# Four-layer conditioned network with gMLP, latent-attention and HGRN mixers

A Trainium2 kernel in Tile, and a series of changes to it. Each change is traced through the code, then its result is given.

The kernel walks a stage list of four mixers, each followed by a feed-forward stage, over an activation `x` that stays in SBUF as eight chunks of 128 features by 256 tokens. `unit()` streams weight blocks through `raw` tiles, splits each into a high and a low F32R part on the Scalar and Vector engines, and `mm3` sums three Tensor-engine products into PSUM. Conditioning vectors are computed alongside in small pieces by `ada_tensor` and `ada_vector`, and `need` runs all that a stage depends on before the stage uses it. Tiles come from tagged pools with a few slots each. Tile derives the semaphores from traced reads and writes, and `tc.issue_after` adds edges for issue order.

## The inputs

The reference program's inputs, by name, type and shape:

~~~text
x: float32 [1, 256, 1024]
c: float32 [1, 1024]
positions: int32 [1, 256]
ada_w: float32 [4, 1024, 6144]
ada_b: float32 [4, 6144]
mix_norm_g: float32 [4, 1024]
ffn_norm_g: float32 [4, 1024]
gm_w_in: float32 [2, 1024, 4096]
gm_ln_g: float32 [2, 2048]
gm_ln_b: float32 [2, 2048]
gm_w_s: float32 [2, 8, 128, 128]
gm_b_s: float32 [2, 8, 128]
gm_w_out: float32 [2, 2048, 1024]
mla_w_a: float32 [1, 1024, 448]
mla_q_norm_g: float32 [1, 256]
mla_kv_norm_g: float32 [1, 128]
mla_w_qb: float32 [1, 256, 1536]
mla_w_kvb: float32 [1, 128, 2048]
mla_w_o: float32 [1, 1024, 1024]
hg_lb: float32 [4, 1024]
hg_w_in: float32 [1, 1024, 4096]
hg_norm_g: float32 [1, 128]
hg_w_o: float32 [1, 1024, 1024]
ff_w_up: float32 [4, 1024, 5632]
ff_conv_w: float32 [4, 3, 5632]
ff_conv_b: float32 [4, 5632]
ff_w_down: float32 [4, 2816, 1024]
final_g: float32 [1024]
~~~

## The kernel

This version passes the check below. Parts that the changes do not touch are left out, as marked.

~~~python
import contextlib
import math
from contextlib import ExitStack
import numpy as np
import concourse.bass as bass
from concourse import mybir
F32 = mybir.dt.float32
F32R = mybir.dt.float32r
I32 = mybir.dt.int32
U8 = mybir.dt.uint8
AF = mybir.ActivationFunctionType
ALU = mybir.AluOpType
AX = mybir.AxisListType
PSUM = bass.MemoryType.PSUM
D = 1024
S = 256
L = 4
P = 128
KC = D // P
EPS = 1e-6
NF = 22
GI = 2048
NRAW = 5
GAPS = [3, 0, 5, 4, 7, 3, 4, 0]
GAPW = 7
GAPBIG = 4
LAST = 2
GCH = 6
KOUT = 1
VVAT = (1, 1)
ESACT = 1
OUTS = ((0, 0, 4), (0, 4, 4), (1, 0, 4), (1, 4, 4))
CONVAT = (3,)
SQACT = [3, 7]
WARM = 12
FIRST = "a0 d v0 a1 a2 d v1 a3 v2 a4 d v3 a5 v4 a6 d v5 a7 v6 p v7"
DMA_AHEAD = 1
LAG = 2
OLAG = 1
ROPE = 1
MLA_ADA = 6
HGF = 2
HGO = "o0 o1 s0 a0 o2 s1 a1 n0 o3 s2 n1 w0 s3 n2 w1 n3 w2 w3"
STLAG = 3
ADA_P = [(0, 5), (1, 2), (1, 3), (2, 4), (2, 5), (3, 1), (3, 3), (3, 4), (3, 5)]
ADA_D = [(0, 2), (0, 3), (0, 4), (1, 0), (1, 1), (1, 4), (1, 5), (2, 0), (2, 1), (2, 2), (2, 3), (3, 0), (3, 2)]
RATE = {("mix", 0): (0.05, 0.4), ("u", 0): (0.1, 0.9), ("go", 0): (0.35, 0.7), ("up", 0): (0.05, 0.05),
        ("dn", 0): (0.0, 0.8), ("mix", 1): (1.85, 0.6), ("up", 1): (0.05, 0.2), ("dn", 1): (0.0, 0.85),
        ("mix", 2): (0.05, 0.4), ("lev", 2): (0.9, 0.25), ("hout", 2): (0.25, 1.05), ("up", 2): (0.0, 0.15),
        ("dn", 2): (0.1, 1.0), ("mix", 3): (0.1, 1.6), ("u", 3): (0.05, 1.5), ("go", 3): (0.2, 1.25),
        ("up", 3): (0.35, 0.0), ("dn", 3): (0.0, 0.7)}
MAGIC = 12582912.0
TWO_PI = 2.0 * math.pi
_COLS = {}
_n = 0
for _name, _w in (("mix_g", 32), ("ada_b", 192), ("ffn_g", 32), ("final_g", 8), ("qg", 2), ("kvg", 1),
                  ("gmlb", 32), ("lb", 32), ("hgn", 1)):
    _COLS[_name] = _n
    _n += _w
NPRM = _n
def col(name, i=0):
    return _COLS[name] + i
def consts():
# ... lines 64 to 66 left out
    c["sel"] = sel
    c["ident"] = np.eye(P, dtype=np.float32)
    p = np.arange(P) % 32
    t = np.arange(32)
# ... lines 71 to 80 left out
def build(ctx, tc, A, out, stages=None):
    nc = tc.nc
    pe, act, dve, pool = nc.tensor, nc.scalar, nc.vector, nc.gpsimd
    if stages is None:
        stages = [(k, l) for l in range(L) for k in ("mix", "ffn")] + [("fin", 0)]
    one = ctx.enter_context(tc.tile_pool(name="one", bufs=1))
    wp = ctx.enter_context(tc.tile_pool(name="wp", bufs=1))
    tp = ctx.enter_context(tc.tile_pool(name="tp", bufs=1))
    pp = ctx.enter_context(tc.tile_pool(name="pp", bufs=1, space=PSUM))
    def big(name, shape=(P, 2048), dt=F32):
        return tp.tile(list(shape), dt, tag="big", name=name, bufs=10)
    def t1(name, w=256, dt=F32):
        return tp.tile([P, w], dt, tag="t1", name=name, bufs=6)
    def t2(name, shape=(P, 512), dt=F32):
        return tp.tile(list(shape), dt, tag="t2", name=name, bufs=3)
    def sm(name, w, dt=F32):
        return tp.tile([P, w], dt, tag="sm", name=name, bufs=6)
    def acc(name, shape=(P, 512)):
        return pp.tile(list(shape), F32, tag="acc", name=name, bufs=4)
    def misc(name, shape=(P, 512)):
        return pp.tile(list(shape), F32, tag="misc", name=name, bufs=3)
    x = one.tile([P, KC, S], F32, name="x")
    prm = one.tile([P, NPRM], F32, name="prm")
    for i in range(2):
        nc.sync.dma_start(x[:, 4 * i : 4 * i + 4, :], A["x"][:, 4 * i : 4 * i + 4, :])
    cin = one.tile([P, 8], F32, name="cin")
    nc.scalar.dma_start(cin[:], A["c"])
    n0, n1 = _COLS["ada_b"] + 48, _COLS["lb"]
    nc.scalar.dma_start(prm[:, :n0], A["prm"][:, :n0])
    sel = one.tile([P, 4], F32, name="sel")
    nc.scalar.dma_start(sel[:], A["sel"])
    ident = one.tile([P, P], F32, name="ident")
    gmask = one.tile([P, 6, 32], U8, name="gmask")
    freq = one.tile([P, 2], F32, name="freq")
    def late_consts():
        with tc.issue_after(state["lastdma"]):
            nc.sync.dma_start(prm[:, n1:], A["prm"][:, n1:])
            nc.sync.dma_start(ident[:], A["ident"])
            nc.sync.dma_start(freq[:], A["freq"])
            gm32 = t1("gm32", 192, I32)
            nc.sync.dma_start(gm32[:], A["gmask"].rearrange("p a b -> p (a b)"))
        dve.tensor_copy(gmask[:], gm32[:].rearrange("p (a b) -> p a b", a=6))
    onesw = one.tile([P, P], F32, name="ones")
    pool.memset(onesw[:], 1.0)
    ones = onesw[:, 0:32]
    epsc = one.tile([P, 1], F32, name="epsc")
    pool.memset(epsc[:], EPS)
    cact = one.tile([P, 8], F32, name="cact")
    act.activation(cact[:], cin[:], AF.Silu)
    def crep(kc):
        return cact[:, kc : kc + 1].broadcast_to([P, 32])
    cbc = one.tile([P, D], F32, name="cbc")
    def late_c():
        with tc.issue_after(state["lastdma"]):
            nc.sync.dma_start(cbc[:], A["cb"])
        act.activation(cbc[:], cbc[:], AF.Silu)
    plan = []
    def want(aps):
        plan.extend(aps)
    state = {"dma": 0, "conv": 0, "use": 0, "ahead": 2, "chain": (), "left": 99, "tag": "raw", "p": 0.0, "d": 0.0, "gap": 0, "rate": {"p": 0.0, "d": 0.0}}
    raws = []
    ready = []
    halves = []
    def dma_next():
        ap, n = plan[state["dma"]]
        raw = wp.tile([P, 2048], F32, tag="raw", name=f"raw{state['dma']}", bufs=NRAW)
        state["dma"] += 1
        if state["dma"] == 1:
            nc.sync.dma_start(raw[:, :1024], ap[:, :1024])
            raw_, ap = raw[:, 1024:], ap[:, 1024:]
        else:
            raw_ = raw[:, :n]
        i = nc.sync.dma_start(raw_, ap)
        state["lastdma"] = getattr(i, "ins", i)
        raws.append((raw, n))
    def conv_half():
        if not halves:
            if state["dma"] == state["conv"]:
                if state["dma"] == len(plan):
                    return
                dma_next()
            raw, n = raws.pop(0)
            ready.append([])
            halves.extend((raw, o, min(1024, n - o), state["conv"]) for o in range(0, n, 1024))
            state["conv"] += 1
        raw, o, w, n = halves.pop(0)
        wh = wp.tile([P, 1024], F32R, tag="wh", name=f"wh{n}_{o}", bufs=5)
        wl = wp.tile([P, 1024], F32R, tag="wl", name=f"wl{n}_{o}", bufs=5)
        with contextlib.ExitStack() as es:
            for ins in state["chain"]:
                es.enter_context(tc.issue_after(ins))
            act.copy(wh[:, :w], raw[:, o : o + w])
            i = dve.tensor_tensor(wl[:, :w], raw[:, o : o + w], wh[:, :w].bitcast(F32), op=ALU.subtract)
            state["sub"] = getattr(i, "ins", i)
        ready[-1].append((wh, wl))
    def unit(ahead=None, more=DMA_AHEAD):
        u = state["use"]
        ahead = state["ahead"] if ahead is None else ahead
        while state["dma"] < min(len(plan), u + ahead + (more if u else 0)):
            dma_next()
        while state["conv"] < min(len(plan), u + ahead) or halves:
            conv_half()
        state["use"] += 1
        r = ready.pop(0)
        pacing()
        return r
    def pace(kind, l, left=None, tag=None):
        state["rate"] = dict(zip("pd", RATE[kind, l]))
        state["gap"] = GAPS[2 * l + (kind in ("up", "dn"))]
        if left is not None:
            state["left"] = left
        if tag is not None:
            state["tag"] = tag
    def hl(parts, o, n):
        i, r = divmod(o, 1024)
        return parts[i][0][:, r : r + n], parts[i][1][:, r : r + n]
    def mm3(ps, lh, ll, rh, rl, start, stop):
        pe.matmul(ps, lh, rh, start=start, stop=False)
        pe.matmul(ps, lh, rl, start=False, stop=False)
        i = pe.matmul(ps, ll, rh, start=False, stop=stop)
        state["mm"] = getattr(i, "ins", i)
        return i
    mod = one.tile([P, L, 48], F32, name="mod")
    amul = one.tile([P, L, 2, 8], F32, name="amul")
    gate = one.tile([P, L, 2, 8], F32, name="gate")
    def mod_post(l, b0, n):
        part, c = divmod(b0, 8)
        m = mod[:, l, b0 : b0 + n]
        if part in (1, 4):
            name = "mix_g" if part == 1 else "ffn_g"
            g = prm[:, col(name, l * 8 + c) : col(name, l * 8 + c) + n]
            dve.scalar_tensor_tensor(amul[:, l, part // 4, c : c + n], m, 1.0, g, op0=ALU.add, op1=ALU.mult)
        elif part in (2, 5):
            dve.tensor_scalar_add(gate[:, l, part // 5, c : c + n], m, 1.0)
    def mod_store(l, b0, n, ps):
        tr = t1("adat", 32 * n)
        dve.transpose(tr[:], ps)
        c0 = col("ada_b", l * 48 + b0)
        dve.tensor_tensor(mod[:, l, b0 : b0 + n], tr[:].rearrange("p (b i) -> p b i", i=32)[:, :, 0], prm[:, c0 : c0 + n], op=ALU.add)
        mod_post(l, b0, n)
    late = []
    pend = [None, None]
    adaps = pp.tile([P, 2, 256], F32, tag="ada", name="adaps", bufs=1)
    def ada_tile(name, shape):
        if state["tag"] == "big":
            return big(name, shape)
        return wp.tile(list(shape), F32, tag="raw", name=name, bufs=NRAW)
    def ada_tensor(l, u):
        def load(i):
            raw = ada_tile(f"adaw{l}_{u}_{i}", (P, 2, 4, 256))
            nc.sync.dma_start(raw[:].rearrange("p a b c -> p (a b c)"), A["adap"][ADA_P.index((l, u)), i])
            def run():
                h = ADA_P.index((l, u)) % 2
                ps = adaps[:, h, :]
                if i == 0 and pend[h] in late:
                    late.remove(pend[h])
                    pend[h][1]()
                for k in range(2):
                    kc = 2 * i + k
                    for j in range(4):
                        pe.matmul(ps[32 * j : 32 * j + 32, :], crep(kc), raw[:, k, j, :], start=kc == 0, stop=kc == KC - 1,
                                  tile_position=(0, 32 * j))
                if i == 3:
                    pend[h] = (state["use"], lambda: mod_store(l, 8 * u, 8, ps), (l, u))
                    late.append(pend[h])
            return run
        return [lambda i=i: load(i) for i in range(4)]
    def ada_vector(l, u):
        def load(i):
            raw = ada_tile(f"adaw{l}_{u}_{i}", (P, 2, D))
            nc.sync.dma_start(raw[:].rearrange("p a b -> p (a b)"), A["adad"][ADA_D.index((l, u)), i])
            def run():
                for e in range(2):
                    b = 8 * u + 2 * i + e
                    c0 = col("ada_b", l * 48 + b)
                    dve.tensor_tensor_reduce(raw[:, e, :], raw[:, e, :], cbc[:], 1.0, prm[:, c0 : c0 + 1], ALU.mult, ALU.add,
                                             mod[:, l, b : b + 1])
                if i == 3:
                    mod_post(l, 8 * u, 8)
            return run
        return [lambda i=i: load(i) for i in range(4)]
    firsts = {}
    def ada_first(l, c):
        raw = wp.tile([P, KC, 4, 64], F32, tag="raw", name=f"adaf{c}", bufs=NRAW)
        nc.sync.dma_start(raw[:].rearrange("p a b c -> p (a b c)"), A["ada0"][l, c])
        ps = misc(f"adaf{c}", (P, 64))
        with contextlib.ExitStack() as es:
            if "pe" in firsts:
                es.enter_context(tc.issue_after(firsts["pe"]))
            for kc in range(KC):
                for j in range(4):
                    i = pe.matmul(ps[32 * j : 32 * j + 32, :], crep(kc), raw[:, kc, j, :], start=kc == 0, stop=kc == KC - 1,
                                  tile_position=(0, 32 * j))
            firsts["pe"] = getattr(i, "ins", i)
        firsts[c] = ps
    def first_store(l, c):
        tr = t1(f"adaft{c}", 64)
        dve.transpose(tr[:], firsts[c][:])
        for e in range(2):
            b = 8 * e + c
            dve.tensor_tensor(mod[:, l, b : b + 1], tr[:, 32 * e : 32 * e + 1], prm[:, col("ada_b", l * 48 + b) : col("ada_b", l * 48 + b) + 1],
                              op=ALU.add)
        mod_post(l, 8 + c, 1)
    todo = {"p": [], "d": []}
    loaded = {"p": [], "d": []}
    owner = {"p": [], "d": []}
    def ada_load(m):
        if todo[m]:
            loaded[m].append((state["use"], todo[m].pop(0)(), state["tag"] == "big"))
    def ada_run(m):
        if not loaded[m]:
            ada_load(m)
        if loaded[m]:
            loaded[m].pop(0)[1]()
            owner[m].pop(0)
    def flush(upto=None, mid=0):
        for e in list(late):
            if e[0] - mid < state["use"] if upto is None else e[2] <= upto:
                late.remove(e)
                e[1]()
    def need(l, u):
        for m in "pd":
            while owner[m] and min(owner[m]) <= (l, u):
                ada_run(m)
        flush((l, u))
# ... lines 306 to 322 left out
    def stat_add(ps, sq, first, last):
        for j in range(4):
            pe.matmul(ps[32 * j : 32 * j + 32, :64], ones, sq[:, 64 * j : 64 * j + 64], start=first, stop=last,
                      tile_position=(0, 32 * j))
    def stat_new(name):
        return misc(name, (P, 64))
    def rms_bc(ps, n, name, pieces=1):
        sd = sm(f"sd{name}", 64)
        i0 = act.activation(sd[:], ps[:], AF.Sqrt, bias=epsc[:], scale=1.0 / n)
        rs = sm(f"rs{name}", 64)
        i1 = dve.reciprocal(rs[:], sd[:])
        state["chain"] = (getattr(i0, "ins", i0), getattr(i1, "ins", i1))
        bc = [misc(f"bc{name}", (P, S // pieces)) for i in range(pieces)]
        for j in range(4):
            i, o = divmod(64 * j, S // pieces)
            pe.matmul(bc[i][:, o : o + 64], sel[:, j : j + 1].broadcast_to([P, P]), rs[:], start=True, stop=True)
        return bc[0] if pieces == 1 else bc
# ... lines 340 to 354 left out
    hh = one.tile([P, KC, S], F32R, name="hh")
    hlo = one.tile([P, KC, S], F32R, name="hlo")
    def modulate_chunk(l, which, c, bc):
        b = 24 * which + c
        sh = mod[:, l, b : b + 1]
        t = t1("nt")
        dve.scalar_tensor_tensor(t[:], x[:, c, :], amul[:, l, which, c : c + 1], bc, op0=ALU.mult, op1=ALU.mult)
        act.activation(hh[:, c, :], t[:], AF.Identity, bias=sh)
        dve.scalar_tensor_tensor(hlo[:, c, :], t[:], sh, hh[:, c, :].bitcast(F32), op0=ALU.add, op1=ALU.subtract)
    def modulated(l, which):
        bc = rms_bc(cur["st"], D, f"n{l}{which}")
        while loaded["p"]:
            ada_run("p")
        need(l, 1 + 3 * which)
        for c in range(KC):
            modulate_chunk(l, which, c, bc[:])
            if c in CONVAT:
                conv_half()
    def residual(l, which, c, ps):
        need(l, 2 + 3 * which)
        dve.scalar_tensor_tensor(x[:, c, :], ps, gate[:, l, which, c : c + 1], x[:, c, :], op0=ALU.mult, op1=ALU.add)
        square_chunk(c)
    def split(h, lo, src):
        act.copy(h, src)
        dve.tensor_tensor(lo, src, h.bitcast(F32), op=ALU.subtract)
    def pair(name, apart):
        if apart:
            return [acc(f"{name}a", (P, S))[:], misc(f"{name}b", (P, S))[:]]
        t = acc(name, (P, 2, S))
        return [t[:, 0, :], t[:, 1, :]]
    def hilo(name, n):
        t = [[], []]
        for i in range((n + 7) // 8):
            for e in range(2):
                t[e].append(big(f"{name}{'hl'[e]}{i}", (P, 8, S), F32R))
        def view(e):
            def at_(c, w=1):
                v = t[e][c // 8]
                return v[:, c % 8, :] if w == 1 else v[:, c % 8 : c % 8 + w, :]
            return at_
        return view(0), view(1)
    def proj_pair(src_h, src_l, nk, name, outer=False):
        w = unit()
        ps = acc(name, (P, 2, S))
        if outer:
            for k in range(nk):
                for g in range(2):
                    a, b = hl(w, (g * nk + k) * P, P)
                    mm3(ps[:, g, :], a, b, src_h(k), src_l(k), k == 0 and g == 0, k == nk - 1 and g == 1)
            return ps
        for g in range(2):
            for k in range(nk):
                a, b = hl(w, (g * nk + k) * P, P)
                mm3(ps[:, g, :], a, b, src_h(k), src_l(k), k == 0, k == nk - 1)
            if g == 0:
                flush(mid=1)
        return ps
# ... lines 412 to 425 left out
    def proj_tok_first(name, sink, start=None):
        ps = [acc(f"{name}{i}") for i in range(4)]
        def chunk(kc):
            if kc % 2 == 0:
                firsts["w"] = unit(1, 0) if start else unit(2)
            with contextlib.ExitStack() as es:
                if start and kc < KC - 1:
                    es.enter_context(tc.issue_after(firsts["pe"]))
                for b in range(2):
                    a, bl = hl(firsts["w"], (kc % 2) * 1024 + b * 512, 512)
                    for t in range(2):
                        mm3(ps[2 * b + t][:], hh[:, kc, t * P : t * P + P], hlo[:, kc, t * P : t * P + P], a, bl, kc == 0, kc == KC - 1)
            firsts["pe"] = state["mm"]
# ... lines 439 to 447 left out
    def gmlp_units(j):
        want([(A["gmv"][j, i], 2048) for i in range(8)])
        want([(A["gmu"][j, i], 2048) for i in range(8)])
        want([(A["gmo"][j, i], 2048) for i in range(8)])
    def gmlp(l, j, start=None):
        v = [big(f"v{t}") for t in range(2)]
        sums = sm("vsum", 8)
        def sink(b, t, ps):
            i = act.activation(v[t][:, 512 * b : 512 * b + 512], ps[:], AF.Gelu_apprx_tanh, accum_out=sums[:, 4 * t + b : 4 * t + b + 1])
            state["gelu"] = getattr(i, "ins", i)
# ... lines 458 to 463 left out
        def squares(q):
            for t in range(2):
                jk = t2("jk")
                act.activation(jk[:], v[t][:, 512 * q : 512 * q + 512], AF.Square, bias=nsh[:, t : t + 1],
                               accum_out=ss[:, 4 * t + q : 4 * t + q + 1])
        dve.tensor_reduce(nsh[:], sums[:].rearrange("p (t q) -> p t q", t=2)[:, :, 0:3], axis=AX.X, op=ALU.add)
        dve.tensor_scalar_mul(nsh[:], nsh[:], -4.0 / (3 * GI))
        for q in range(3):
            squares(q)
        Gb = big("Gb")
        nc.scalar.dma_start(Gb[0:1, :], A["gmg"][j : j + 1])
        pool.partition_broadcast(Gb[:], Gb[0:1, :])
        wr = big("ws", (P, 2, 8, P))
        ws = wr[:, 0]
        rsum = wr[:, 1]
        nc.scalar.dma_start(ws, A["gmws"][j])
        bs = big("bs", (P, 8, P))
        bsf = bs[:].rearrange("p g t -> p (g t)")
        nc.scalar.dma_start(bsf[0:1, :], A["gmbs"][j : j + 1])
        pool.partition_broadcast(bsf, bsf[0:1, :])
        proj_tok(4, "v", sink, 3)
        pool.affine_select(ws, ws, pattern=[[0, 8], [1, P]], compare_op=ALU.is_ge, fill=0.0, base=0,
                           channel_multiplier=-1)
        for h in range(2):
            ps = misc("rsum")
            pe.matmul(ps[:], onesw[:], wr[:, 0, 4 * h : 4 * h + 4, :].rearrange("p g t -> p (g t)"), start=True, stop=True)
            act.copy(rsum[:, 4 * h : 4 * h + 4, :].rearrange("p g t -> p (g t)"), ps[:])
        wsp = big("wsp", (P, 2, 8, P))
        mu = sm("mu", 2)
        nmu = sm("nmu", 2)
        var = sm("var", 2)
        rs = sm("vrs", 2)
        dve.tensor_reduce(mu[:], sums[:].rearrange("p (t q) -> p t q", t=2), axis=AX.X, op=ALU.add)
        dve.tensor_scalar_mul(nmu[:], mu[:], -1.0 / GI)
        with tc.issue_after(state["gelu"]):
            warm = act.activation(sm("warm", 1)[:], epsc[:], AF.Sqrt)
        squares(3)
        dve.tensor_tensor(mu[:], nmu[:], nsh[:], op=ALU.subtract)
        dve.tensor_tensor(mu[:], mu[:], mu[:], op=ALU.mult)
        dve.tensor_reduce(var[:], ss[:].rearrange("p (t q) -> p t q", t=2), axis=AX.X, op=ALU.add)
        dve.scalar_tensor_tensor(var[:], var[:], 1.0 / GI, mu[:], op0=ALU.mult, op1=ALU.subtract)
        root = act.activation(rs[:], var[:], AF.Sqrt, bias=epsc[:])
        rec = dve.reciprocal(rs[:], rs[:])
        for g in (slice(0, 2), slice(2, 8)):
            for t in range(2):
                dve.tensor_scalar_mul(wsp[:, t, g], ws[:, g], rs[:, t : t + 1])
        for q in range(4):
            sl = slice(512 * q, 512 * q + 512)
            for t in range(2):
                dve.scalar_tensor_tensor(v[t][:, sl], v[t][:, sl], nmu[:, t : t + 1], Gb[:, sl], op0=ALU.add, op1=ALU.mult)
        yh, yl = hilo("y", 16)
        pace("u", l)
        for i in range(8):
            ps = proj_pair(hk, lk, KC, f"u{i}")
            if i == 0:
                state["chain"] = tuple(getattr(s, "ins", s) for j, s in enumerate((warm, rec, root)) if GCH >> j & 1)
            u = t2("u", (P, 2, S))
            with tc.issue_after(getattr(root, "ins", root)):
                act.activation(u[:], ps[:], AF.Gelu_apprx_tanh)
            g = i
            sv = misc("sv", (P, 2, 2, P))
            for e in range(2):
                dt = 2 * i + e
                for t in range(2):
                    pe.matmul(sv[:, e, t, :], v[t][:, dt * P : dt * P + P], wsp[:, t, g, :], start=True, stop=True)
            gt = t2("gt", (P, 2, 2, P))
            r = t1("gr")[:].rearrange("p (e t) -> p e t", e=2)
            for e in range(2):
                c0 = col("gmlb", j * 16 + 2 * i + e)
                dve.scalar_tensor_tensor(r[:, e], rsum[:, g, :], prm[:, c0 : c0 + 1], bs[:, g, :], op0=ALU.mult, op1=ALU.add)
            dve.tensor_tensor(gt[:], sv[:], r[:].unsqueeze(2).broadcast_to([P, 2, 2, P]), op=ALU.add)
            dve.tensor_tensor(u[:], u[:], gt[:].rearrange("p e t s -> p e (t s)"), op=ALU.mult)
            split(yh(2 * i, 2), yl(2 * i, 2), u[:])
        pace("go", l)
        for i in range(8):
            w = unit(LAST if i == 7 else None)
            ps = acc(f"go{i}", (P, S))
            for k in range(16):
                a, b = hl(w, k * P, P)
                mm3(ps[:], a, b, yh(k), yl(k), k == 0, k == 15)
                if k == 7:
                    flush(mid=1)
            residual(l, 0, i, ps[:])
    tables = []
    def rope_tables():
        qr = big("qr", (P, 8, S))
        tables.append(qr)
        cs, sn = qr[:, 5, :], qr[:, 6, :]
        pi_ = t1("posi", S, I32)
        nc.sync.dma_start(pi_[:], A["pos"])
        ang = t1("ang")
        dve.tensor_copy(ang[:], pi_[:])
# ... lines 556 to 560 left out
        for dst, off in ((sn, 0.0), (cs, 0.25)):
            n = t1("rn")
            dve.tensor_scalar(n[:], ang[:], 1.0 / TWO_PI, off, op0=ALU.mult, op1=ALU.add)
            dve.tensor_scalar_add(n[:], n[:], MAGIC)
            dve.tensor_scalar_add(n[:], n[:], -MAGIC)
# ... lines 566 to 575 left out
    def mla_units():
        want([(A["mla_a"][0], 2048), (A["mla_a"][1], 2048)])
        want([(A["mla_qb"][i], 2048) for i in range(2)])
        want([(A["mla_kvb"], 2048)])
        want([(A["mla_o"][i], 2048) for i in range(4)])
    def mla(l):
# ... lines 582 to 612 left out
        def rope(dst, a, b):
            ta, tb = t1("ra"), t1("rb")
            dve.tensor_tensor(ta[:], a, cs, op=ALU.mult)
            dve.tensor_tensor(tb[:], b, sn, op=ALU.mult)
            dve.tensor_tensor(dst, ta[:], tb[:], op=ALU.add)
# ... lines 618 to 625 left out
        vv = big("vv", (P, 2, D))
        for half in range(2):
            w = unit()
            for t in range(4):
                ps = acc("q", (P, 2, S))
                for g in range(2):
                    for k in range(2):
                        a, b = hl(w, ((2 * t + g) * 2 + k) * P, P)
                        mm3(ps[:, g, :], a, b, ch[:, k, :], cl[:, k, :], k == 0, k == 1)
                if half == 0:
                    act.copy(qn[:, 2 * t : 2 * t + 2, :], ps[:])
                else:
                    rope(qr[:, t, :], ps[:, 0, :], ps[:, 1, :])
        w = unit()
        for t in range(4):
            ps = acc("kn", (P, 2, S))
            for g in range(2):
                a, b = hl(w, (2 * t + g) * P, P)
                mm3(ps[:, g, :], a, b, ch[:, 2, :], cl[:, 2, :], True, True)
            act.copy(kn[:, 2 * t : 2 * t + 2, :], ps[:])
        def values(b, w=w):
            for t in range(2):
                ps = acc("vv")
                a, bl = hl(w, 1024 + 512 * b, 512)
                mm3(ps[:], ch[:, 2, t * P : t * P + P], cl[:, 2, t * P : t * P + P], a, bl, True, True)
                act.copy(vv[:, t, 512 * b : 512 * b + 512], ps[:])
        kro = qr[:, 5, :]
        act.copy(kro[64:P, :], kr[64:P, :])
        pool.memset(kr[64:P, :], 0.0)
        pool.memset(kro[0:64, :], 0.0)
        krs_ = (kr, kro)
        yh, yl = hilo("o", 8)
        mask = qr[:, 7, :]
        pool.memset(mask, 0.0)
        pool.affine_select(mask[:, P:S], mask[:, P:S], pattern=[[-1, P]], compare_op=ALU.is_ge, fill=-3.0e38, base=0, channel_multiplier=1)
        spans = ((0, P), (P, S))
        def scores(h):
            s = misc("sc")
            e = t2("e", (P, 384))
            mx = sm("mx", 2)
            nb = sm("nb", 2)
            su = sm("su", 2)
            for t, (o, n) in enumerate(spans):
                pe.matmul(s[:, o : o + n], qn[:, h, t * P : t * P + P], kn[:, h, :n], start=True, stop=False)
                pe.matmul(s[:, o : o + n], qr[:, h // 2, t * P : t * P + P], krs_[h % 2][:, :n], start=False, stop=True)
            for t, (o, n) in enumerate(spans):
                dve.tensor_tensor(e[:, o : o + n], s[:, o : o + n], mask[:, S - n : S], op=ALU.add)
                dve.tensor_reduce(mx[:, t : t + 1], e[:, o : o + n], axis=AX.X, op=ALU.max)
            dve.tensor_scalar_mul(nb[:], mx[:], -scale)
            for t, (o, n) in enumerate(spans):
                act.activation(e[:, o : o + n], e[:, o : o + n], AF.Exp, bias=nb[:, t : t + 1], scale=scale, accum_out=su[:, t : t + 1])
            dve.reciprocal(su[:], su[:])
            for t, (o, n) in enumerate(spans):
                if ESACT >> t & 1:
                    act.activation(e[:, o : o + n], e[:, o : o + n], AF.Copy, scale=su[:, t : t + 1])
                else:
                    dve.tensor_scalar_mul(e[:, o : o + n], e[:, o : o + n], su[:, t : t + 1])
            return e
        pts_ = {}
        def turn(h, e):
            pt = misc("pt")
            for i in range(3):
                pe.transpose(pt[:, i * P : i * P + P], e[:, i * P : i * P + P], ident[:])
            pts = t2("pts", (P, 384))
            act.copy(pts[:], pt[:, :384])
            pts_[h] = pts
        def weigh(h):
            pts = pts_.pop(h)
            po = misc("po", (P, S))
            hs = slice(h * P, h * P + P)
            pe.matmul(po[:, 0:P], vv[:, 0, hs], pts[:, 0:P], start=True, stop=True)
            pe.matmul(po[:, P:S], vv[:, 0, hs], pts[:, P : 2 * P], start=True, stop=False)
            pe.matmul(po[:, P:S], vv[:, 1, hs], pts[:, 2 * P : 3 * P], start=False, stop=True)
            split(yh(h), yl(h), po[:])
# ... lines 700 to 717 left out
        def __init__(self, l, yh, yl):
            self.l, self.yh, self.yl = l, yh, yl
            self.ps = None
# ... lines 721 to 732 left out
    def hg_units():
        for n in ("hg_f", "hg_q", "hg_i", "hg_g", "hg_o"):
            want([(A[n][i], 2048) for i in range(4)])
    def hg_bounds():
        lbp = prm[:, col("lb") : col("lb") + 32].rearrange("p (d h) -> p d h", d=4)
        mx = one.tile([P, 8], F32, name="lbmx")
# ... lines 739 to 742 left out
        e = one.tile([P, 4, 8], F32, name="lbe")
# ... lines 744 to 746 left out
        su = one.tile([P, 8], F32, name="lbsu")
# ... lines 748 to 753 left out
        lb = one.tile([P, 2, 8], F32, name="lb")
# ... lines 755 to 759 left out
    def hgrn(l):
# ... lines 761 to 779 left out
        for i in range(4):
            ps = proj_pair(hk, lk, KC, "hq")
            act.copy(q[:, 2 * i : 2 * i + 2, :], ps[:])
        at = big("at", (P, 16, P))
        pool.memset(at[:], 0.0)
        pool.memset(a32, 0.0)
        def halves(t, m):
            v = t.rearrange("p h (n two m) -> p (h n) two m", two=2, m=m)
            return v[:, :, 0, :], v[:, :, 1, :]
        def grams(kx, qx, idx):
            ps = misc("gram", (P, 16, 32))
            for h in range(8):
                for b in range(8):
                    j, blk = b % 4, b // 4
                    pe.matmul(ps[32 * j : 32 * j + 32, h * 2 + blk, :], kx[:, h, 32 * b : 32 * b + 32], qx[:, h, 32 * b : 32 * b + 32],
                              start=True, stop=True, tile_position=(0, 32 * j))
            dve.copy_predicated(a32, gmask[:, idx, :].unsqueeze(1).broadcast_to([P, 16, 32]), ps[:])
        def sums(prod, n, dst, mask):
            ps = misc("psum", (P, 16, n))
            v = prod.rearrange("p (a j i) -> p a j i", a=16, j=4)
            for j in range(4):
                pe.matmul(ps[32 * j : 32 * j + 32], ones, v[:, :, j, :], start=True, stop=True, tile_position=(0, 32 * j))
            dve.copy_predicated(dst, mask.unsqueeze(1).broadcast_to([P, 16, n]), ps[:])
        iv = big("hi", (P, 2, D))
        sg = big("hsg", (P, 8, S))
        def isink(b, t, ps):
            act.copy(iv[:, t, 512 * b : 512 * b + 512], ps[:])
        def gpair(i):
            ps = proj_pair(hk, lk, KC, "hg")
            act.copy(sg[:, 2 * i : 2 * i + 2, :], ps[:])
        own = sg[:].rearrange("p h t -> p (h t)")
        for i in range(4):
            c = slice(2 * i, 2 * i + 2)
            dve.tensor_tensor(sg[:, c, :], q[:, c, :], k[:, c, :], op=ALU.mult)
        sums(own, 32, a32, gmask[:, 0, :])
        pace("lev", l)
        m = 1
        lev = 0
        while m <= 128:
            qk = qks[lev % 2]
            f_, s_ = halves(qk, m)
# ... lines 821 to 885 left out
        def recur(i):
# ... lines 887 to 897 left out
            sqs[i] = sq
        def root(i):
            st = misc("hst", (P, P))
            for j in range(4):
                pe.matmul(st[32 * j : 32 * j + 32, :], ones, sqs[i][:, P * j : P * j + P], start=True, stop=True, tile_position=(0, 32 * j))
            sd = t1("osd", P)
            act.activation(sd[:], st[:], AF.Sqrt, bias=epsc[:], scale=1.0 / P)
            dve.reciprocal(sd[:], sd[:])
            sqs[i] = sd
        def normed(i):
            sd = sqs[i]
            s2 = slice(2 * i, 2 * i + 2)
            bc = misc("obc", (P, 2, S))
            for j in range(4):
                pe.matmul(bc[:].rearrange("p g t -> p (g t)")[:, P * j : P * j + P], sel[:, j : j + 1].broadcast_to([P, P]), sd[:],
                          start=True, stop=True)
            dve.scalar_tensor_tensor(o_[:, s2, :], o_[:, s2, :], prm[:, col("hgn") : col("hgn") + 1], bc[:], op0=ALU.mult, op1=ALU.mult)
            split(yh(2 * i, 2), yl(2 * i, 2), o_[:, s2, :])
# ... lines 916 to 920 left out
    def conv_load(l):
        convs[l] = tp.tile([P, 176], F32, tag="cwb", name=f"cwb{l}", bufs=2)
        with tc.issue_after(state["lastdma"]):
            nc.sync.dma_start(convs[l][:], A["cwb"][l])
    def ffn_units(l):
        want([(A["up"][l, i], 2048) for i in range(NF)])
        for piece in range(3):
            want([(A[f"dn{piece}"][l, i], 2048 if piece < 2 else 1536) for i in range(4)])
# ... lines 929 to 965 left out
    def final():
        y = big("fo", (P, KC, S))
        for c in range(KC):
            act.activation(y[:, c, :], x[:, c, :], AF.Identity, scale=prm[:, col("final_g", c) : col("final_g", c) + 1])
        bc = rms_bc(cur["st"], D, "fin", 2)
        for i, (e, c, w) in enumerate(OUTS):
            t = slice(P * e, P * e + P)
            v = y[:, c : c + w, t]
            dve.tensor_tensor(v, v, bc[e][:].unsqueeze(1).broadcast_to([P, w, P]), op=ALU.mult)
            (nc.scalar if i % 2 else nc.sync).dma_start(out[:, c : c + w, t], v)
    for kind, l in stages:
        if kind == "mix":
# ... lines 978 to 980 left out
                mla_units()
            else:
                hg_units()
        elif kind == "ffn":
            ffn_units(l)
    kind0, l0 = stages[0]
    quick = kind0 == "mix" and l0 % 3 == 0
    if not quick:
        nc.sync.dma_start(prm[:, n0:n1], A["prm"][:, n0:n1])
        nc.sync.dma_start(cbc[:], A["cb"])
        act.activation(cbc[:], cbc[:], AF.Silu)
    warm = misc("warmup", (P, P))
    for i in range(WARM):
        pe.matmul(warm[:], onesw[:], onesw[:], start=True, stop=True)
    sq0 = big("sq0", (P, KC, S))
    for c in range(KC):
        if c in SQACT:
            act.activation(sq0[:, c, :], x[:, c, :], AF.Square)
        else:
            dve.tensor_tensor(sq0[:, c, :], x[:, c, :], x[:, c, :], op=ALU.mult)
    act.activation(sm("warm", 1)[:], sq0[:, SQACT[-1], 0:1], AF.Sqrt)
    cur["st"] = stat_new("st")
    for c in range(KC):
        stat_add(cur["st"], sq0[:, c, :], c == 0, c == KC - 1)
    for m, units in (("p", ADA_P), ("d", ADA_D)):
        for l, u in units:
            todo[m] += (ada_tensor if m == "p" else ada_vector)(l, u)
            owner[m] += [(l, u)] * 4
    early = True
    for kind, l in stages:
        if kind != "fin" and not quick and early:
            early = False
            late_consts()
        if kind == "mix":
            if not quick:
                conv_load(l)
                pace("mix", l, {0: 24, 1: 9, 2: 20}[l % 3], {0: "raw", 1: "big", 2: "raw"}[l % 3])
            if l % 3 == 0:
                if quick:
                    quick = False
                    ada_first(l, 0)
                    bc0 = rms_bc(cur["st"], D, "n0")
                    def start(chunk):
                        for step in FIRST.split():
                            if step == "d":
                                dma_next()
                                continue
                            if step == "p":
                                with tc.issue_after(state["lastdma"]):
                                    nc.sync.dma_start(prm[:, n0:n1], A["prm"][:, n0:n1])
                                conv_load(l)
                                late_c()
                                continue
                            c = int(step[1])
                            if step[0] == "a":
                                if c:
                                    ada_first(l, c)
                                first_store(l, c)
                                modulate_chunk(l, 0, c, bc0[:])
                            else:
                                chunk(c)
# ... lines 1042 to 1051 left out
        elif kind == "ffn":
            modulated(l, 1)
            pace("up", l, 33, "big")
            ffn(l)
        else:
# ... lines 1057 to 1059 left out
def pack(i):
    f = {k: np.ascontiguousarray(np.asarray(v)) for k, v in i.items()}
    def cols(v):
        return v.reshape(-1, P).T
    def bt(W, tiles, per):
        K = W.shape[0]
        t = np.stack([W[:, c] for c in tiles])
        t = t.reshape(len(tiles) // per, per, K // P, P, P).transpose(0, 3, 1, 2, 4)
        return np.ascontiguousarray(t).reshape(len(tiles) // per, P, per * K)
    def at(W):
        n = W.shape[1] // 512
        t = W.reshape(2, 4, P, n, 512).transpose(3, 0, 2, 1, 4)
        return np.ascontiguousarray(t).reshape(n * 2, P, 2048)
    def atk(W):
        return np.ascontiguousarray(W.reshape(4, 2, P, D).transpose(0, 2, 1, 3)).reshape(4, P, 2048)
    def rng(a, n):
        return np.arange(a, a + n)
    r = consts()
    r["x"] = np.ascontiguousarray(f["x"][0].T.reshape(KC, P, S).transpose(1, 0, 2))
    r["prm"] = np.ascontiguousarray(np.concatenate(
        [cols(f[k]) for k in ("mix_norm_g", "ada_b", "ffn_norm_g", "final_g", "mla_q_norm_g", "mla_kv_norm_g", "gm_ln_b",
                              "hg_lb", "hg_norm_g")], 1))
    r["cwb"] = np.stack([np.concatenate([cols(f["ff_conv_w"][l]), cols(f["ff_conv_b"][l])], 1) for l in range(L)])
    aw = f["ada_w"]
    r["c"] = np.ascontiguousarray(cols(f["c"]))
    ap = aw.reshape(L, 4, 2, P, 6, 8, 4, 32)
    r["adap"] = np.stack([ap[l, :, :, :, u].transpose(0, 2, 1, 4, 3, 5).reshape(4, P, 2048) for l, u in ADA_P])
    r["adad"] = np.stack([np.ascontiguousarray(aw[l, :, u * D : u * D + D].T).reshape(4, 2, P, D).transpose(0, 2, 1, 3).reshape(4, P, 2048)
                          for l, u in ADA_D])
    r["cb"] = np.ascontiguousarray(np.broadcast_to(f["c"], (P, D)))
    r["ada0"] = np.ascontiguousarray(aw[:1, :, :2048].reshape(1, KC, P, 2, 8, 4, 32).transpose(0, 4, 2, 1, 5, 3, 6)).reshape(1, 8, P, 2048)
    r["pos"] = np.ascontiguousarray(np.broadcast_to(f["positions"], (P, S)))
    wi = f["gm_w_in"]
    r["gmu"] = np.stack([bt(w, [rng(t * P, P) for t in range(16)], 2) for w in wi])
    r["gmv"] = np.stack([np.concatenate([atk(w[:, GI : GI + D]), at(w[:, GI + D :])]) for w in wi])
    r["gmo"] = np.stack([bt(w, [rng(t * P, P) for t in range(8)], 1) for w in f["gm_w_out"]])
    r["gmg"] = f["gm_ln_g"]
    r["gmbs"] = f["gm_b_s"].reshape(2, -1)
    r["gmws"] = np.ascontiguousarray(f["gm_w_s"].transpose(0, 3, 1, 2))
    wa = f["mla_w_a"][0]
    x1, x2 = rng(384, 32), rng(416, 32)
# ... lines 1101 to 1107 left out
    r["mla_qb"] = bt(wq, tq, 8)
    wk = f["mla_w_kvb"][0].reshape(P, 8, 2, P)
    r["mla_kvb"] = np.ascontiguousarray(wk.transpose(0, 2, 1, 3)).reshape(P, 2048)
    r["mla_o"] = atk(f["mla_w_o"][0])
    hw = f["hg_w_in"][0]
# ... lines 1113 to 1122 left out
def kernel(**inputs):
# ... lines 1124 to 1128 left out
    aps = {k: nc.dram_tensor(k, a.shape, mybir.dt.from_np(a.dtype), kind="ExternalInput").ap() for k, a in arrays.items()}
    out = nc.dram_tensor("out", (P, KC, S), F32, kind="ExternalOutput").ap()
# ... lines 1131 to 1136 left out
~~~

## The check

Each version is built for the chip and then run in the instruction-level simulator with its race detector on. The run must end, and the outputs must be finite and agree with the reference within bounds. A version can fail by a data race (a PSUM bank conflict among them), a semaphore race, a deadlock, NaN or inf, wrong values, a read of memory that it has not written, or a refusal by the build. The simulator fills memory that was never written with NaN and refuses most reads of bytes that still belong to an earlier tile. Tile gives a tile its slot at its first write; tiles of one tag take their slots in the order in which the code first writes them, while other ready work may be reordered; a deadlock over slots is found when the kernel is built.

## Change 1, to the kernel above

~~~diff
--- before.py
+++ after.py
@@ -649,17 +649,13 @@
                 a, bl = hl(w, 1024 + 512 * b, 512)
                 mm3(ps[:], ch[:, 2, t * P : t * P + P], cl[:, 2, t * P : t * P + P], a, bl, True, True)
                 act.copy(vv[:, t, 512 * b : 512 * b + 512], ps[:])
-        kro = qr[:, 5, :]
-        act.copy(kro[64:P, :], kr[64:P, :])
-        pool.memset(kr[64:P, :], 0.0)
-        pool.memset(kro[0:64, :], 0.0)
-        krs_ = (kr, kro)
         yh, yl = hilo("o", 8)
         mask = qr[:, 7, :]
         pool.memset(mask, 0.0)
         pool.affine_select(mask[:, P:S], mask[:, P:S], pattern=[[-1, P]], compare_op=ALU.is_ge, fill=-3.0e38, base=0, channel_multiplier=1)
         spans = ((0, P), (P, S))
         def scores(h):
+            r0 = 64 * (h % 2)
             s = misc("sc")
             e = t2("e", (P, 384))
             mx = sm("mx", 2)
@@ -667,7 +663,7 @@
             su = sm("su", 2)
             for t, (o, n) in enumerate(spans):
                 pe.matmul(s[:, o : o + n], qn[:, h, t * P : t * P + P], kn[:, h, :n], start=True, stop=False)
-                pe.matmul(s[:, o : o + n], qr[:, h // 2, t * P : t * P + P], krs_[h % 2][:, :n], start=False, stop=True)
+                pe.matmul(s[:, o : o + n], qr[r0 : r0 + 64, h // 2, t * P : t * P + P], kr[r0 : r0 + 64, :n], start=False, stop=True)
             for t, (o, n) in enumerate(spans):
                 dve.tensor_tensor(e[:, o : o + n], s[:, o : o + n], mask[:, S - n : S], op=ALU.add)
                 dve.tensor_reduce(mx[:, t : t + 1], e[:, o : o + n], axis=AX.X, op=ALU.max)
~~~

The zero-padded copy kro is dropped, and the second score matmul of head h now contracts only 64 partitions, rows r0 to r0 + 63 of qr and kr. Two things are to be checked: whether kr holds the same rotated key in rows 64 to 127 as in rows 0 to 63, and whether the 64-row matmul accumulates onto the same region of s that the qn matmul opened.

In the kernel above an odd head reads `kro`, whose live rows come from `act.copy(kro[64:P, :], kr[64:P, :])`, and an even head reads `kr` after `pool.memset(kr[64:P, :], 0.0)`. Rows 64 to 127 of `kr` therefore already supplied every odd head's key, and rows 0 to 63 every even head's. With the memsets gone, `kr[r0 : r0 + 64, :n]` names those same rows. The 64 rows no longer contracted had only multiplied zeros, and `h // 2` still picks the pair 0 to 3 that `rope` wrote into `qr`.

Both score matmuls name `s[:, o : o + n]` on all 128 partitions. The Trainium skill's page "TensorE: Matmul & The Clock Gate" says that matmuls complete in program order, so the one with `start=False` adds to what the `qn` matmul wrote. The second span's `start=True` clears the bits of the whole 2 KiB bank, but the first span's two matmuls precede it and their data stays. Start partitions 0 and 64 are legal row tiles, so the scores are unchanged.

Verdict: it passes the check.

Result: the version passed the check.

## Change 2, on top of change 1

~~~diff
--- before.py
+++ after.py
@@ -120,6 +120,7 @@
             gm32 = t1("gm32", 192, I32)
             nc.sync.dma_start(gm32[:], A["gmask"].rearrange("p a b -> p (a b)"))
         dve.tensor_copy(gmask[:], gm32[:].rearrange("p (a b) -> p a b", a=6))
+        late_c()
     onesw = one.tile([P, P], F32, name="ones")
     pool.memset(onesw[:], 1.0)
     ones = onesw[:, 0:32]
@@ -1025,7 +1026,6 @@
                                 with tc.issue_after(state["lastdma"]):
                                     nc.sync.dma_start(prm[:, n0:n1], A["prm"][:, n0:n1])
                                 conv_load(l)
-                                late_c()
                                 continue
                             c = int(step[1])
                             if step[0] == "a":
~~~

The call of late_c, which loads cbc and applies Silu to it, moves from step "p" of the first mix stage to the end of late_consts. Two things are to be checked: whether state["lastdma"] is set by the time late_consts calls late_c, and whether cbc is written before the first tensor_tensor_reduce of ada_vector that reads it.

`dma_next` sets `state["lastdma"]`, and `FIRST` calls it at each "d" of the first mix stage. `late_consts` is guarded by `not quick and early`, and `quick` becomes False only inside that stage, so its call is traced at `("ffn", 0)`. The key has been set by then, and this place holds.

With the default stage list `quick` starts True, so the load of `cbc` under `if not quick:` is skipped. In layer 0 the "go" loop of `gmlp` calls `residual(l, 0, i, ps[:])`, which calls `need(0, 2)`. `ADA_D` begins with `(0, 2)`, so `owner["d"]` begins with four such entries, and `need` runs every one that is left before it returns. Their four pieces hold eight `dve.tensor_tensor_reduce`, each reading `cbc[:]`.

All eight are traced within `("mix", 0)`, while the DMA and the Silu of `late_c` are traced one stage later. Tile orders by trace, so the reads have no earlier writer to wait for, and the later DMA waits for them instead. The Vector engine reads `cbc` while no instruction has filled it.

Verdict: it reads memory that it has not written, or goes out of bounds.

Result: the version read memory that it had not written, or went out of bounds.

~~~text
RuntimeError: Attempt to read data for sbuf tensor cbc_85 (id: 16) accessed memory that's uninitialized
~~~

## Change 3, on top of change 1

~~~diff
--- before.py
+++ after.py
@@ -120,6 +120,7 @@
             gm32 = t1("gm32", 192, I32)
             nc.sync.dma_start(gm32[:], A["gmask"].rearrange("p a b -> p (a b)"))
         dve.tensor_copy(gmask[:], gm32[:].rearrange("p (a b) -> p a b", a=6))
+        late_c()
     onesw = one.tile([P, P], F32, name="ones")
     pool.memset(onesw[:], 1.0)
     ones = onesw[:, 0:32]
@@ -983,8 +984,6 @@
     quick = kind0 == "mix" and l0 % 3 == 0
     if not quick:
         nc.sync.dma_start(prm[:, n0:n1], A["prm"][:, n0:n1])
-        nc.sync.dma_start(cbc[:], A["cb"])
-        act.activation(cbc[:], cbc[:], AF.Silu)
     warm = misc("warmup", (P, P))
     for i in range(WARM):
         pe.matmul(warm[:], onesw[:], onesw[:], start=True, stop=True)
~~~

late_consts now ends with a call of late_c, the call in step "p" stays, and the load of cbc in the not-quick branch is removed. Two things are to be checked: whether each reader of cbc sees values passed through Silu exactly once, and whether a second DMA into cbc is ordered after the earlier tensor_tensor_reduce reads without a circular wait.

`late_c` traces `nc.sync.dma_start(cbc[:], A["cb"])` and then `act.activation(cbc[:], cbc[:], AF.Silu)`, with no reader between them. With the default list `quick` starts True, so the removed lines were not executed. The call in step "p" stands as in the version it starts from, so reductions traced before `late_consts` see one load and one Silu. At `("ffn", 0)` the second DMA replaces all 1024 columns with raw values before the second Silu, so Silu is never applied to its own output.

The second DMA overwrites bytes that earlier `dve.tensor_tensor_reduce` read, and Tile makes it wait for each of them. Those reductions wait for their own weight piece, the first Silu and `prm`, all traced ahead of `late_consts`. The `tc.issue_after(state["lastdma"])` edge also points back, to a weight load, which takes any free one of the five `raw` slots; those of earlier weight blocks are returned by `conv_half`, which does not read `cbc`. `cbc` lives in pool `one` and needs no new slot. Reductions traced later wait for the second Silu, so these waits all point backward.

Verdict: it passes the check.

Result: the version passed the check.

## Change 4, to the kernel above

~~~diff
--- before.py
+++ after.py
@@ -487,7 +487,9 @@
         for h in range(2):
             ps = misc("rsum")
             pe.matmul(ps[:], onesw[:], wr[:, 0, 4 * h : 4 * h + 4, :].rearrange("p g t -> p (g t)"), start=True, stop=True)
-            act.copy(rsum[:, 4 * h : 4 * h + 4, :].rearrange("p g t -> p (g t)"), ps[:])
+            (dve.tensor_copy if start else act.copy)(rsum[:, 4 * h : 4 * h + 4, :].rearrange("p g t -> p (g t)"), ps[:])
+        if start:
+            conv_half()
         wsp = big("wsp", (P, 2, 8, P))
         mu = sm("mu", 2)
         nmu = sm("nmu", 2)
@@ -506,7 +508,7 @@
         rec = dve.reciprocal(rs[:], rs[:])
         for g in (slice(0, 2), slice(2, 8)):
             for t in range(2):
-                dve.tensor_scalar_mul(wsp[:, t, g], ws[:, g], rs[:, t : t + 1])
+                act.activation(wsp[:, t, g], ws[:, g], AF.Copy, scale=rs[:, t : t + 1])
         for q in range(4):
             sl = slice(512 * q, 512 * q + 512)
             for t in range(2):
~~~

When start is given, the rsum copies move to the Vector engine and one extra conv_half follows them; the scaling of ws into wsp moves to the Scalar engine in all cases. Two things are to be checked: whether the extra wh and wl tiles get slots without waiting on later readers and ready stays in step, and whether AF.Copy multiplies by the finished rs.

`conv_half` opens a new unit only when `halves` is empty: it appends to `ready`, queues the 1024-column halves and raises `conv`. A half left over by the extra call is drained by `or halves` in the next `unit()`, before `ready.pop(0)`. No unit opens while one is left, so `ready[-1]` always belongs to the half in hand. The extra `wh` and `wl` are simply the next ones in the same sequence. Each tag has five slots, a slot is returned by the `mm3` calls that read its half, and those read halves written earlier, so none waits for the new one.

`root` writes `rs` on the Scalar engine, `rec` inverts it in place on the Vector engine, and the four activations then read `rs[:, t : t + 1]`. Tile orders that read behind `rec`. The Trainium skill's page "ScalarE: Activation LUTs" gives the result as func(scale * in + bias), with scale allowed per partition, so Copy yields `ws` times the finished `rs`. Slices 0 to 2 and 2 to 8 cover all eight groups. The Vector engine may read fp32 PSUM for the `rsum` copies.

Verdict: it passes the check.

Result: the version passed the check.

## Change 5, to the kernel above

~~~diff
--- before.py
+++ after.py
@@ -120,6 +120,7 @@
             gm32 = t1("gm32", 192, I32)
             nc.sync.dma_start(gm32[:], A["gmask"].rearrange("p a b -> p (a b)"))
         dve.tensor_copy(gmask[:], gm32[:].rearrange("p (a b) -> p a b", a=6))
+        late_c()
     onesw = one.tile([P, P], F32, name="ones")
     pool.memset(onesw[:], 1.0)
     ones = onesw[:, 0:32]
~~~

late_consts now ends with a call of late_c, so cbc is loaded and passed through Silu there in addition to the existing places. Two things are to be checked: whether the repeated DMA into cbc waits for all earlier tensor_tensor_reduce reads, and whether every later read of cbc follows a Silu applied once to freshly loaded values.

`late_consts` is traced once, at `("ffn", 0)`, because `early` is cleared there and `quick` turns False only inside the first mix stage. By then step "p" has already traced one `late_c`. The repeated `nc.sync.dma_start(cbc[:], A["cb"])` writes bytes that the `dve.tensor_tensor_reduce` of layer 0 read. Tile records each such read of `cbc` and makes the DMA wait for all of them. Their inputs are weight pieces, `prm` and the first Silu, all traced earlier, so none of them waits for the repeated DMA.

The DMA covers the whole tile of 128 rows by 1024 columns, so no value already passed through Silu survives it. The in-place `act.activation(cbc[:], cbc[:], AF.Silu)` follows directly and waits for the DMA's full completion count. A reduction traced afterwards depends on that activation and cannot see the raw load. Both loads take the same `A["cb"]`, so reads before and after `late_consts` get the same numbers, each passed through Silu once.

Verdict: it passes the check.

Result: the version passed the check.
